# A change to a kernel

A Trainium2 kernel in raw Bass. Each change is traced through the code before it is run; then its result is given, and at the end why.

## The inputs

From the reference program:

~~~python
D_MODEL = 1024
BATCH = 1
SEQ = 2048
DEPTH = 1
CHUNK = 64
Q_BLOCK = 128
EPS = 1e-6
NEG_INF = -1e30
ATT_HEADS = 8
ATT_KV_HEADS = 2
ATT_HEAD_DIM = 64
ATT_Q_WIDTH = ATT_HEADS * ATT_HEAD_DIM
ATT_KV_WIDTH = ATT_KV_HEADS * ATT_HEAD_DIM
IDX_HEADS = 8
IDX_DIM = 32
TOPK_MAX = 256
ROPE_THETA = 500000.0
ROPE_FRACTION = 4
MLSTM_HEADS = 4
MLSTM_HEAD_DIM = 128
MLSTM_WIDTH = MLSTM_HEADS * MLSTM_HEAD_DIM
CONV_WIDTH = 4
N_GROUPS = 4
EXPERTS_PER_GROUP = 8
N_EXPERTS = N_GROUPS * EXPERTS_PER_GROUP
TOP_K_EXPERTS = 2
D_EXPERT = 512
MOE_BLOCK = 128
SPLIT_SIZES = (ATT_Q_WIDTH, ATT_KV_WIDTH, ATT_KV_WIDTH,
               IDX_HEADS * IDX_DIM, IDX_DIM, IDX_HEADS,
               MLSTM_WIDTH, MLSTM_WIDTH, MLSTM_WIDTH, MLSTM_WIDTH,
               MLSTM_HEADS, MLSTM_HEADS,
               D_MODEL, D_MODEL)
D_IN_PROJ = sum(SPLIT_SIZES)
kernel_name = 'hybrid_dsa_mlstm_hmoe_block'
~~~

The reference program's inputs, by name, type and shape:

~~~text
x: float32 [1, 2048, 1024]
positions: int32 [1, 2048]
g_norm_mix: float32 [1, 1024]
w_in: float32 [1, 1024, 5168]
g_q_att: float32 [1, 64]
g_k_att: float32 [1, 64]
w_conv_mlstm: float32 [1, 4, 1024]
b_conv_mlstm: float32 [1, 1024]
b_igate: float32 [1, 4]
b_fgate: float32 [1, 4]
g_norm_mlstm_out: float32 [1, 512]
w_proj_att: float32 [1, 512, 1024]
w_proj_mlstm: float32 [1, 512, 1024]
w_out: float32 [1, 1024, 1024]
g_norm_moe: float32 [1, 1024]
w_router_group: float32 [1, 1024, 4]
b_router_group: float32 [1, 4]
w_router_expert: float32 [1, 1024, 32]
b_router_expert: float32 [1, 32]
w_exp_gate: float32 [1, 32, 1024, 512]
w_exp_up: float32 [1, 32, 1024, 512]
w_exp_down: float32 [1, 32, 512, 1024]
~~~

## The kernel

This version passes the check below. Parts that the changes do not touch are left out, as marked.

~~~python
import math
from contextlib import ExitStack
import concourse.bass as bass
from concourse import mybir
import numpy as np
F32 = mybir.dt.float32
F32R = mybir.dt.float32r
BF16 = mybir.dt.bfloat16
I32 = mybir.dt.int32
U32 = mybir.dt.uint32
ALU = mybir.AluOpType
ACT = mybir.ActivationFunctionType
AX = mybir.AxisListType
P = 128
SEQ, DM = 2048, 1024
# ... lines 16 to 21 left out
AH, AKV, AD = 8, 2, 64
# ... lines 23 to 25 left out
MH, MD = 4, 128
# ... lines 27 to 43 left out
        self.eng, self.sem, self.done, self.at, self.k = eng, sem, 0, 0, 0
# ... lines 45 to 70 left out
        def sem(name):
            held.append(nc.alloc_semaphore(prefix + name))
            if name in first:
                nc.gpsimd.sem_inc(held[-1], START)
            return held[-1]
# ... lines 76 to 107 left out
def merge_and_output(pg, LG, BI, shared):
# ... lines 109 to 115 left out
    with ExitStack() as c:
        sb = lambda n, s, d=F32: c.enter_context(nc.sbuf_tensor("o_" + n, s, d))
        sem = pg.semaphores(c, "o_")
# ... lines 119 to 125 left out
        X, XT, SQ = sb("x", [P, 2, DM]), sb("xT", [P, KT, P]), sb("sq", [P, DM], BF16)
# ... lines 127 to 152 left out
        def _(sp):
# ... lines 154 to 177 left out
            def residual(t):
# ... lines 179 to 182 left out
                sp.dma_start(X[:, t % 2, :], i["x"][t * P:(t + 1) * P, :]).then_inc(x_in[t % 2], 16)
# ... lines 184 to 218 left out
        def _(pool):
# ... lines 220 to 225 left out
            for t in range(NT):
                rows, b = slice(t * P, (t + 1) * P), t % 2
                pool.wait_ge(x1_ok, t + 1)
                pool.dma_start(x1_d[rows, :], X[:, b, :]).then_inc(st1[b], 16)
# ... lines 230 to 235 left out
        def _(act):
# ... lines 237 to 266 left out
            def squares(t):
# ... lines 268 to 273 left out
                nc.scalar.activation(SQ[:, :], X[:, b, :], ACT.Square, accum_out=ss[:, b:b + 1]).then_inc(sq_ok, 1)
# ... lines 275 to 302 left out
        def _(dve):
# ... lines 304 to 345 left out
            def output(t):
# ... lines 347 to 349 left out
                v.scalar_tensor_tensor(out=X[:, b, :], in0=po[:, :], scalar=0.5, in1=X[:, b, :], op0=ALU.mult, op1=ALU.add).then_inc(x1_ok, 1)
# ... lines 351 to 355 left out
                v.scalar_tensor_tensor(out=XN[:, b, :], in0=X[:, b, :], scalar=rs[:, b:b + 1], in1=G[:, :],
# ... lines 357 to 391 left out
        def _(pe):
# ... lines 393 to 403 left out
            def transposes(t, z):
# ... lines 405 to 408 left out
                for k in range(4):
                    last = nc.tensor.transpose(pt[:, k, :], X[:, t % 2, (4 * z + k) * P:(4 * z + k + 1) * P], IDN[:, :])
# ... lines 411 to 450 left out
def route_and_experts(pg, LG, BI, shared):
# ... lines 452 to 455 left out
    with ExitStack() as c:
        sb = lambda n, s, d=F32: c.enter_context(nc.sbuf_tensor("e_" + n, s, d))
        sem = pg.semaphores(c, "e_", "y_ps ya_ok yv_ok")
# ... lines 459 to 463 left out
        TO, TOF, to, pad = sb("to", [P, NBLK], I32), sb("to_f", [P, NBLK]), sb("to_now", [P, 3], I32), sb("pad", [P, 1])
# ... lines 465 to 469 left out
        BE = sb("be", [1, LAST + 1], I32)
# ... lines 471 to 492 left out
        nb, be, bs, le, ef = sb("nb", [P, NE]), sb("blocks_end", [P, NE]), sb("bs", [P, 1, NE]), sb("le", [P, NE]), sb("ef", [P, 1])
# ... lines 494 to 520 left out
        def _(sp):
            def load_gate_up(e, cond, last=None):
                for u in range(KT):
                    if last is not None:
# ... lines 525 to 528 left out
            def load_down(e, cond, last=None):
                for k in range(KH):
                    if last is not None:
# ... lines 532 to 716 left out
        def _(act):
            act.wait_ge(ex_in, 1)
            nc.scalar.activation(ge, ge, ACT.Exp).then_inc(ex_ok, 1)
            act.wait_ge(ex_in, 2)
            nc.scalar.activation(xp[:, :, :], df[:, :, :], ACT.Exp).then_inc(ex_ok, 1)
# ... lines 722 to 733 left out
            def gate_up_weights(n, lo, hi, first=False):
                for u in range(lo, hi):
# ... lines 736 to 777 left out
        def _(dve):
# ... lines 779 to 789 left out
            def first_max(x, m, hot, pri, w):
                n = x.shape[2]
                s(v.tensor_reduce(m[:, :, 0], x, AX.X, ALU.max))
                s(v.tensor_tensor(pri, x, m.broadcast_to([P, NT, n]), ALU.is_equal))
                s(v.tensor_tensor(pri, pri, w.broadcast_to([P, NT, n]), ALU.mult))
                s(v.tensor_reduce(mt[:, :, 0], pri, AX.X, ALU.max))
# ... lines 796 to 800 left out
            s(v.tensor_reduce(il, sel.rearrange("p t g e -> p t e g"), AX.X, ALU.add))
# ... lines 802 to 806 left out
            s(v.tensor_reduce(gs[:, :, 0], ge, AX.X, ALU.add))
# ... lines 808 to 835 left out
            s(v.tensor_reduce(SLf[:, :, 0], T2.rearrange("p k t e -> p (k t) e"), AX.X, ALU.add))
# ... lines 837 to 871 left out
            def gate_up_weights(n, lo, hi):
                for u in range(lo, hi):
# ... lines 874 to 936 left out
def project_head(pg, h_hi, h_lo, w_raw, w_hi, w_lo):
    nc, i = pg.nc, pg.i
    proj = pg.dram("projT", (CT * P, SEQ))
    qh_d, kh_d = pg.dram("q_parts", (2, AH * AD, SEQ)), pg.dram("k_parts", (2, AKV * AD, SEQ))
# ... lines 941 to 944 left out
        sem = pg.semaphores(c)
        w_v = i["w_in"].rearrange("(k p) n -> p k n", p=P)
        head_operands(pg, c, sem, h_hi, h_lo, w_v, w_raw, w_hi, w_lo)
def head_operands(pg, c, sem, h_hi, h_lo, w_v, w_raw, w_hi, w_lo):
# ... lines 949 to 951 left out
    X, T1, T2, SQ = sb("x", [P, 3, 512]), sb("t1", [P, 2, 512]), sb("t2", [P, 512]), sb("sq", [P, 3, 512])
    HI, LO = sb("hi", [P, 2, 512], F32R), sb("lo", [P, 2, 512], F32R)
# ... lines 954 to 970 left out
    XT = 8
# ... lines 972 to 989 left out
    def _(sp):
        def load(m):
            tile = ORDER[m] if m < HEAD else m
            sp.wait_ge(wl_ok, m)
            sp.dma_start(w_raw[:, :, :], w_v[:, :, tile * P:(tile + 1) * P]).then_inc(w_in, 16)
        def store(u):
# ... lines 996 to 1002 left out
            for s, part in enumerate((HI, LO)):
# ... lines 1004 to 1007 left out
                elif tile == 4:
                    out = pg.d["k_parts"][s, :, cols(q)]
# ... lines 1010 to 1029 left out
        load(1)
        for t in range(XT, NT):
            tokens(t)
        for u in range(HUNITS + 3):
            if IDX <= u < KEY or PLAIN <= u < HUNITS:
                tile = ORDER[u // NCH]
                sp.wait_ge(x_ok, u + 1)
                sp.dma_start(proj[tile * P:(tile + 1) * P, cols(u % NCH)], X[:, u % 3, :]).then_inc(x_st[u % NCH], 16)
            if 3 <= u < PLAIN + 3:
                store(u - 3)
            if u % NCH == 2 and u // NCH + 2 < HEAD + READY:
                load(u // NCH + 2)
# ... lines 1042 to 1051 left out
    def _(pool):
# ... lines 1053 to 1068 left out
        for u in range(ROPED):
# ... lines 1070 to 1073 left out
            nc.gpsimd.tensor_tensor(T1[:, u % 2, :], X[:, u % 3, :], TAB[:, angle_table(u), cols(u % NCH)], ALU.mult).then_inc(t1_ok, 1)
    @block.tensor
    def _(pe):
# ... lines 1077 to 1107 left out
        def prepare(u):
# ... lines 1109 to 1111 left out
            if u < ROPED:
                if u >= 2:
                    pe.wait_ge(t2_ok, u - 1)
                nc.tensor.matmul(rot[:, u % 2, :], (turn_i if u < KEY else turn_a)[:, :], X[:, u % 3, :], start=True, stop=True).then_inc(rot_ok, 1)
# ... lines 1116 to 1118 left out
            elif u >= IDX:
                for t in range(4):
                    last = nc.tensor.transpose(aux[:, u % 2, t * P:(t + 1) * P], X[:, u % 3, t * P:(t + 1) * P], ident[:, :])
# ... lines 1122 to 1139 left out
    def _(act):
# ... lines 1141 to 1145 left out
        def take(u):
# ... lines 1147 to 1156 left out
            if KEY <= u < ROPED:
                g = 1 if u < KEY + NCH else 0
                nc.scalar.activation(X[:, u % 3, :], ps[:, u % 4, :], ACT.Identity, scale=gains[:, g:g + 1]).then_inc(x_ok, 1)
# ... lines 1160 to 1162 left out
            else:
                nc.scalar.copy(X[:, u % 3, :], ps[:, u % 4, :]).then_inc(x_ok, 1)
# ... lines 1165 to 1333 left out
SCORE_STEPS = [(n, h, lo, hi) for quad in QUADS for _, n in quad for h in range(IH) for lo, hi in pieces(n)]
AT_ONCE = 2 * KT
class Pace:
# ... lines 1337 to 1348 left out
    def total(self):
        for quad in QUADS:
            for _, n in quad:
                for h in range(IH):
                    for lo, hi in pieces(n):
                        self.score(hi - lo, h)
# ... lines 1355 to 1362 left out
def tail_and_index(pg, h_hi, h_lo, w_raw, w_hi, w_lo):
# ... lines 1364 to 1366 left out
    with ExitStack() as c:
        sb = lambda n, s, d=F32: c.enter_context(nc.sbuf_tensor("x_" + n, s, d))
        sem = pg.semaphores(c, "x_")
# ... lines 1370 to 1396 left out
        def _(sp):
            def load(m):
                at, w = cols(m)
                if m > READY:
                    sp.wait_ge(wl_ok, m - READY)
                sp.dma_start(w_raw[:, :, 0:w], w_v[:, :, at:at + w]).then_inc(w_in, 16)
# ... lines 1403 to 1409 left out
            for m in range(TAIL):
                store(NCH * m)
                store(NCH * m + 1)
                if m + 2 < TAIL:
                    load(m + 2)
# ... lines 1415 to 1419 left out
        def _(pool):
            def load(x):
                if x >= 2:
                    pool.wait_ge(z_ok, sum(IH * len(pieces(n)) for n in BLOCKS[:x - 1]))
                src = pg.d["iq_parts"].rearrange("s (h d) n -> s d h n", d=ID)
                for k in range(4):
                    pool.dma_start(IQ[k * ID:(k + 1) * ID, x % 2, :, :].bitcast(F32), src[k // 2, :, :, BLOCKS[x] * P:(BLOCKS[x] + 1) * P]
                                   ).then_inc(iq_in[x % 2], 16)
# ... lines 1428 to 1431 left out
            load(0)
            load(1)
            nc.gpsimd.memset(neg[:, :], NEG)
            nc.gpsimd.memset(onei[:, :], 1)
            for z in (cnt, need, thr):
                nc.gpsimd.memset(z[:, :], 1.0 if z is thr else 0.0)
# ... lines 1438 to 1441 left out
            for g, quad in enumerate(QUADS):
                for k in range(len(quad)):
                    if x + k + 2 < len(BLOCKS):
                        load(x + k + 2)
# ... lines 1446 to 1451 left out
        def _(pe):
# ... lines 1453 to 1472 left out
            def z(k):
                n, h, lo, hi = SCORE_STEPS[k]
                x = BLOCKS.index(n)
                if h == 0 and lo == 0:
# ... lines 1477 to 1479 left out
                for a in range(lo, hi, 512):
                    e = min(hi, a + 512)
                    last = nc.tensor.matmul(zp[:, k % 2, a - lo:e - lo], IQ[:, x % 2, h, :], IK[:, a:e], start=True, stop=True)
# ... lines 1483 to 1490 left out
            for quad in QUADS:
                for _, n in quad:
                    for h in range(IH):
                        for lo, hi in pieces(n):
                            pace.score(hi - lo, h)
# ... lines 1496 to 1509 left out
        def _(act):
# ... lines 1511 to 1530 left out
            def relu(k):
                n, h, lo, hi = SCORE_STEPS[k]
# ... lines 1533 to 1535 left out
                nc.scalar.activation(R[:, k % 2, 0:hi - lo], zp[:, k % 2, 0:hi - lo], ACT.Relu).then_inc(relu_ok, 1)
# ... lines 1537 to 1539 left out
            for g, quad in enumerate(QUADS):
                mine = [(j, n) for j, n in quad if j >= 2]
                act.wait_ge(m_ok, x)
                for _, n in quad:
                    for h in range(IH):
                        for lo, hi in pieces(n):
                            relu(k)
                            k += 1
                            pace.score(hi - lo, h)
# ... lines 1549 to 1575 left out
        def _(dve):
# ... lines 1577 to 1594 left out
            for g, quad in enumerate(QUADS):
                for j, n in quad:
# ... lines 1597 to 1599 left out
                    for h in range(IH):
                        for lo, hi in pieces(n):
                            acc, r = S[:, j, lo:hi], R[:, k % 2, 0:hi - lo]
# ... lines 1603 to 1610 left out
                            pace.score(hi - lo, h)
# ... lines 1612 to 1685 left out
def attend_and_recur(pg, shared):
# ... lines 1687 to 1689 left out
    sum_d, rec_d = pg.dram("exp_sums", (AH, SEQ)), pg.dram("inverse_sums", (AH, SEQ))
    NGRP = SEQ // 512
    RW = MH * NT
    m_d, wi_d, dec_d = pg.dram("m_neg_rows", (RW, P)), pg.dram("inter_rows", (RW, P)), pg.dram("decay_rows", (1, RW))
    end_d, car_d = pg.dram("chunk_ends", (RW, 2)), pg.dram("chunk_carry", (RW, 2))
    R4, E1, HALO = AH // AKV, MD + 1, CONV - 1
    KS_SCALE = MD ** -0.5
    AHEAD, RING = 4, 6
    STEPS = [(n, v) for n in range(NT) for v in range(AKV)]
    FIRST = [sum(n + 1 for n, _ in STEPS[:s]) for s in range(len(STEPS) + 1)]
    FLAT = FIRST[-1]
    at_nm, at_st, at = {0: 0}, {}, 1
    for s, (n, v) in enumerate(STEPS):
        for j in range(n + 1):
            at_st[s, j], at = at, at + 1
            if j == 0 and s + 1 < len(STEPS):
                at_nm[s + 1], at = at, at + 1
    def parts(n):
        return [(a, min(width(n), a + 512)) for a in range(0, width(n), 512)]
    LOG = [R4 * len(parts(n)) for n, _ in STEPS]
# ... lines 1710 to 1716 stand in the diff
    def unit_at(f, off):
        return UNITS_AT.index(f - off) if f - off in UNITS_AT else None
    LAG = 4
    V_AT = (3, 28, 60)
    SPLIT_AT = (8, 40, 80)
    def sums(d, g):
        return d[:, g * 512:(g + 1) * 512].rearrange("h (a b) -> h a b", b=32)
    def ended(f, off):
        return FIRST.index(f - off) - 1 if f - off in FIRST[1:] else None
    with ExitStack() as c:
        sb = lambda n, s, d=F32: c.enter_context(nc.sbuf_tensor("t_" + n, s, d))
        sem = pg.semaphores(c, "t_")
        idb, mxp = sb("ident_b", [P, P], BF16), sb("max_part", [P, 2, R4, 4])
        KS, K2 = sb("k", [P, AKV, SEQ], F32R), sb("k_shift", [P, AKV, SEQ], F32R)
        Q, Q2 = sb("q", [P, 4, AH, P], F32R), sb("q_shift", [P, 4, AH, P], F32R)
        MB = shared[:, 0:4096].bitcast(BF16).rearrange("p (s n) -> p s n", s=4)
        X, MN, WI = sb("m_X", [P, 2, 4, MH, P]), sb("m_MN", [P, 2, MH, P]), sb("m_WI", [P, 2, MH, P])
        units = [shared[:, lo:lo + n * w].rearrange("p (b w) -> p b w", b=n) for lo, n, w in ((4096, 3, 512), (5632, 2, 512), (6656, 3, HALO + 512))]
        CY, YM, GN = units[0], sb("m_Y", [P, 2, MH, P]), sb("m_gain", [P, MH, MD])
        OU, DEC = sb("out", [AD + 1, 2, R4, P]), sb("m_DEC", [P, MH, NT])
# ... lines 1737 to 1740 left out
        idf = sb("ident", [P, P])
        junk = sb("junk", [P, 2, 512], BF16)
        nmx = sb("neg_max", [P, RING, R4])
        PT = sb("probT", [P, 4, 512])
# ... lines 1745 to 1747 left out
        B2 = c.enter_context(nc.psum_tensor("t_B2", [P, 2, 512], F32))
        sum_in, rec_ok, rec_st = sem("sum_in"), sem("rec_ok"), sem("rec_st")
        gF, gI, ge, gl, gb, gd, gc, gM = (sb("g_" + n, [RW, P]) for n in ("F", "I", "e", "l", "b", "d", "cm", "M"))
        gW = sb("g_W", [RW, 4, P])
        bi, bf, one = (sb("g_" + n, [RW, 1]) for n in ("bi", "bf", "one"))
        ends, car, gx, gdec = sb("g_ends", [RW, 2]), sb("g_car", [RW, 2]), sb("g_x", [RW, 1]), sb("g_dec", [RW, 1])
        E4, C4, C2 = sb("g_E4", [MH, NT, 2]), sb("g_C4", [MH, NT + 1]), sb("g_C2", [MH, NT, 2])
        COL = sb("g_cols", [P, 4, MH, NT])
        U, TH = units[2], units[1]
        wt, bt = sb("v_w", [P, CONV, 2 * MH]), sb("v_b", [P, 2 * MH])
        CAUS = sb("m_caus", [P, P])
        QW, AR, MP, KW, T1, T2 = (sb("m_" + n, [P, MH, P]) for n in ("QW", "AR", "PT", "KW", "T1", "T2"))
        SQ = T2
        VO, CN, N1 = (sb("m_" + n, [P, MH, E1]) for n in ("VO", "CN", "N1"))
        den, rec, ss, ms, rs, sc = (sb("m_" + n, [P, MH]) for n in ("den", "rec", "ss", "ms", "rs", "sc"))
        inv = sb("m_powers", [P, 2, MH])
        SUM = sb("sums", [P, NGRP - 1, 32])
        hv = lambda z: z.rearrange("p (a b) n -> p a b n", b=2)
        wide = B2[:, :, :].rearrange("p a (b n) -> p a b n", b=2)[:, :, :, 0:E1]
        setup, idf_ok, idb_ok, row_ok = (sem(n) for n in ("setup", "idf_ok", "idb_ok", "row_ok"))
        k_in = [sem(f"k_in{q}") for q in range(NKC)]
        v_in = [sem(f"v_in{q}") for q in range(NKC)]
        q_in, q2_in = ([sem(f"{z}_in{b}") for b in range(4)] for z in ("q", "q_high"))
        k2_in = [sem(f"k_high_in{q}") for q in range(NKC)]
        mk_in = [sem(f"mask_in{b}") for b in range(4)]
        y_st = [sem(f"y_stored{b}") for b in range(2)]
        mk_set, l_ok, mx_ok, nm_ok, d_ok, st_ok, p_ok, ph_ok, pl_ok, pv_ok, ou_ok, vh_ok, vl_ok = (sem(n) for n in (
            "mask_set", "l_ok", "mx_ok", "nm_ok", "d_ok", "st_ok", "p_ok", "p_hi_ok", "p_lo_ok", "pv_ok", "out_ok", "v_hi_ok", "v_lo_ok"))
        g_w, g_ex, g_tr, g_ev, g_dma, own_s = (sem("g_" + n) for n in ("w", "ex", "tr", "ev", "dma", "own"))
        ss_ok, sc_ok, own_g = sem("m_ss_ok"), sem("m_scale_ok"), sem("own_g")
        g_in, c_in, taps = pg.sw_sem("t_g_in"), pg.sw_sem("t_u_in"), sem("u_taps_ok")
        u_in = [sem(f"u_in{b}") for b in range(3)]
        c_st = [sem(f"u_stored{b}") for b in range(3)]
        pad, y0_ok, tap_ok, th_ok, cy_ok = (sem("u_" + n) for n in ("pad", "y0_ok", "tap_ok", "th_ok", "out_ok"))
        x_in = [sem(f"m_x_in{b}") for b in range(2)]
        r_in = [sem(f"m_rows_in{b}") for b in range(2)]
        ym_st = [sem(f"m_stored{b}") for b in range(2)]
        (m_in, m_set, qw_ok, ar_ok, e_ok, s_ps, mp_ok, kw_ok, v_ps, vo_ok, n_ps, n1_ok, sq_ok, cs_ok, u_ps, cn_ok, t1_ok, h_ok, yt_ps, ym_ok) = (
            sem("m_" + n) for n in ("in", "set", "qw_ok", "ar_ok", "e_ok", "s_ps", "pt_ok", "kw_ok", "v_ps", "v_ok", "n_ps", "n1_ok", "sq_ok",
                                    "scaled_ok", "u_ps", "cn_ok", "t1_ok", "h_ok", "y_ps", "ym_ok"))
        block = c.enter_context(nc.Block())
        def queries(n):
            return pg.d["q_parts"].rearrange("s (h d) n -> s d h n", d=AD)[:, :, :, n * P:(n + 1) * P]
        def mask_loads(n):
            return 16 * (n // 4 if n % 4 < 2 else n // 4 + 1)
        def units_before(b, j):
            return len([k for k in range(j) if k % 3 == b])
        @block.sync
        def _(sp):
            def load(n):
                src = queries(n)
                for k in range(2):
                    sp.dma_start(Q[k * AD:(k + 1) * AD, n % 4, :, :].bitcast(F32), src[0]).then_inc(q_in[n % 4], 16)
                sp.dma_start(Q2[0:AD, n % 4, :, :].bitcast(F32), src[1]).then_inc(q2_in[n % 4], 16)
                if n >= 2:
                    sp.dma_start(MB[:, n % 4, 0:width(n)], pg.d["mask"][n][:, 0:width(n)]).then_inc(mk_in[n % 4], 16)
            def load_unit(j):
# ... lines 1805 to 1807 left out
                lo = max(0, q * 512 - HALO)
                sp.dma_start(U[:, b, HALO - (q * 512 - lo):HALO + 512], pg.d["projT"][C_MQK + m * P:C_MQK + (m + 1) * P, lo:(q + 1) * 512]
# ... lines 1810 to 1814 left out
            def load_chunk(k):
                b, at = k % 2, slice(k * P, (k + 1) * P)
                if k >= 2:
                    sp.wait_ge(ym_ok, k - 1)
                for z, row in ((2, C_MV), (3, C_MO)):
                    sp.dma_start(X[:, b, z, :, :], pg.d["projT"][row:row + MH * MD, at].rearrange("(h p) n -> p h n", p=P)).then_inc(x_in[b], 16)
            def load_convolved(k):
                b, at = k % 2, slice(k * P, (k + 1) * P)
                for s in range(3):
                    sp.wait_ge(c_st[s], 16 * units_before(s, 2 * MH * (k // 4 + 1)))
                for z in range(2):
                    sp.dma_start(X[:, b, z, :, :], qk_d[z * MH:(z + 1) * MH, :, at].rearrange("h p n -> p h n")).then_inc(x_in[b], 16)
            def load_rows(k):
                b = k % 2
                if k >= 2:
                    sp.wait_ge(ar_ok, k - 1)
                    sp.wait_ge(qw_ok, k - 1)
                for to, rows in ((MN, m_d), (WI, wi_d)):
                    sp.dma_start(to[:, b, :, :], rows.rearrange("(h c) n -> c h n", c=NT)[k].partition_broadcast(P)).then_inc(r_in[b], 16)
            def load_keys(q):
                part = slice(q * 512, (q + 1) * 512)
                keys = pg.d["k_parts"].rearrange("s (v d) n -> s d v n", d=AD)[:, :, :, part]
                for k in range(2):
                    sp.dma_start(KS[k * AD:(k + 1) * AD, :, part].bitcast(F32), keys[k]).then_inc(k_in[q], 16)
                sp.dma_start(K2[0:AD, :, part].bitcast(F32), keys[0]).then_inc(k2_in[q], 16)
            def load_values(q):
# ... lines 1841 to 1849 stand in the diff
            load(3)
            load_keys(1)
            sp.dma_start(GN[:, :, :].rearrange("p h n -> p (h n)"), i["g_norm_mlstm_out"].partition_broadcast(P)).then_inc(m_in, 16)
            def side(f):
                if f in (28, 60):
                    load_keys(2 + f // 60)
                if f in V_AT:
                    load_values(V_AT.index(f) + 1)
                if f == 4:
                    sp.wait_ge(g_w, 1)
                    sp.dma_start(end_d, ends[:, :]).then_inc(g_dma, 16)
                if f == 6:
                    sp.wait_ge(g_dma, 16)
                    sp.dma_start(E4[:, :, :], end_d.rearrange("(h c) k -> h c k", c=NT)).then_inc(g_dma, 16)
                if f == 9:
                    sp.wait_ge(g_w, 2)
                    sp.dma_start(car_d.rearrange("(h c) k -> h c k", c=NT), C2[:, :, :]).then_inc(g_dma, 16)
                if f == 11:
                    sp.wait_ge(g_dma, 48)
                    sp.dma_start(car[:, :], car_d).then_inc(g_dma, 16)
# ... lines 1870 to 1878 left out
                j = unit_at(f, 4)
                if j is not None:
                    store_unit(j)
                    if j + 3 < len(UNITS_AT):
                        load_unit(j + 3)
                k = chunk_at(f, -13)
                if k and k > 1:
                    load_chunk(k)
                k = chunk_at(f, -11)
                if k and k > 1:
                    load_convolved(k)
                k = chunk_at(f, -24)
                if k and k > 1:
                    load_rows(k)
                if f == CHUNK0 - 11:
                    load_rows(0)
                if f == CHUNK0 - 9:
                    load_chunk(0)
                if f == CHUNK0 - 6:
                    load_convolved(0)
                if f == CHUNK0 - 3:
# ... lines 1900 to 1902 left out
                k = chunk_at(f, 18)
                if k is not None:
                    sp.wait_ge(ym_ok, k + 1)
                    sp.dma_start(ym_d[:, :, k * P:(k + 1) * P], YM[:, k % 2, :, :]).then_inc(ym_st[k % 2], 16)
            def merge_operands(f, steps):
                stored = len([k for k in range(NT) if CHUNK0 + PERIOD * k + 18 < f])
# ... lines 1909 to 1911 left out
                for b in range(3):
                    sp.wait_ge(c_st[b], 16 * units_before(b, len(UNITS_AT)))
# ... lines 1914 to 1928 left out
            for f in range(FLAT + 20):
                s = ended(f, 1)
                if s is not None and STEPS[s][1] == 1 and STEPS[s][0] + 4 < NT:
                    n = STEPS[s][0]
                    sp.wait_ge(st_ok, at_st[s, n] + 1)
                    load(n + 4)
                if s is not None and STEPS[s] == (NT - 2, 1):
# ... lines 1936 to 1938 left out
                if s is not None:
# ... lines 1940 to 1955 left out
        def _(pool):
# ... lines 1957 to 1966 left out
            identity(nc, pool, idf[:, :], idf_ok)
            pool.wait_ge(idb_ok, 2)
            pool.wait_ge(idf_ok, 2)
# ... lines 1970 to 1979 left out
            own(g.memset(K2[AD:AD + 1, :, 0:512].bitcast(F32), 1.0))
            g.memset(VH[:, :, :, AD:AD + 1].bitcast(F32), 1.0).then_inc(row_ok, 1)
            def diagonal(s):
# ... lines 1983 to 1985 left out
                for h in range(R4):
                    last = g.tensor_scalar(D[:, s % RING, h, :], idf[:, :], nmx[:, s % RING, h:h + 1], None, ALU.mult)
# ... lines 1988 to 1991 left out
            def side(f):
                if f in SPLIT_AT:
                    values_low(SPLIT_AT.index(f) + 1)
                k = chunk_at(f, -3)
                if k is not None:
# ... lines 1997 to 2000 left out
                    g.tensor_tensor(QW[:, :, :], X[:, k % 2, 0], WI[:, k % 2], ALU.mult).then_inc(qw_ok, 1)
                k = chunk_at(f, -6)
                if k is not None:
                    pool.wait_ge(r_in[k % 2], 32 * (k // 2 + 1))
                    if k:
                        pool.wait_ge(mp_ok, k)
                    g.tensor_tensor(AR[:, :, :], MN[:, k % 2], CAUS[:, :].unsqueeze(1).broadcast_to([P, MH, P]), ALU.add).then_inc(ar_ok, 1)
                k = chunk_at(f, 7)
                if k is not None:
                    pool.wait_ge(n_ps, k + 1)
                    if k:
                        pool.wait_ge(cn_ok, k)
                    else:
                        pool.wait_ge(m_in, 32)
                    g.tensor_tensor(CN[:, :, :], CN[:, :, :], DEC[:, :, k:k + 1].broadcast_to([P, MH, E1]), ALU.mult).then_inc(cs_ok, 1)
                k = chunk_at(f, 9)
                if k is not None:
                    pool.wait_ge(ss_ok, k + 1)
                    if k:
                        pool.wait_ge(t1_ok, k)
                    small(g.tensor_tensor(rec[:, :], den[:, :], inv[:, 0, :], ALU.pow))
                    small(g.tensor_tensor(ms[:, :], ss[:, :], rec[:, :], ALU.mult))
                    small(g.tensor_tensor(ms[:, :], ms[:, :], rec[:, :], ALU.mult))
# ... lines 2024 to 2030 stand in the diff
                        pool.wait_ge(yt_ps, k)
                    g.tensor_tensor(T2[:, :, :], T1[:, :, :], GN[:, :, :], ALU.mult).then_inc(h_ok, 1)
            pool.wait_ge(row_ok, 1)
            for s in range(AHEAD):
                diagonal(s)
            values_low(0)
            pool.wait_ge(vl_ok, 1)
            pool.wait_ge(d_ok, AHEAD)
            g.memset(K2[AD:AD + 1, :, 512:SEQ].bitcast(F32), 1.0).then_inc(row_ok, 1)
            pool.wait_ge(row_ok, 2)
            own(g.memset(CAUS[:, :], 0.0))
            own(g.affine_select(out=CAUS[:, :], in_=CAUS[:, :], compare_op=ALU.is_ge, fill=NEG, base=0,
                                pattern=[[1, P]], channel_multiplier=-1))
            g.memset(inv[:, 0, :], -1.0)
            g.memset(inv[:, 1, :], -0.5)
            g.memset(VO[:, :, MD:E1], 1.0)
            g.memset(CN[:, :, :], 0.0).then_inc(m_set, 1)
            pool.wait_ge(m_set, 1)
            for s, (n, v) in enumerate(STEPS):
                for j in range(n + 1):
                    side(FIRST[s] + j)
                if s + AHEAD < len(STEPS):
                    diagonal(s + AHEAD)
            for f in range(FLAT, FLAT + 20):
                side(f)
        @block.tensor
        def _(pe):
            made = 0
            def logits(s, x):
                n, v = STEPS[s]
                h, (lo, hi) = v * R4 + x // len(parts(n)), parts(n)[x % len(parts(n))]
                if x == 0 and v == 0:
# ... lines 2063 to 2068 stand in the diff
            def shift_row(s):
                u = at_nm[s]
                pe.wait_ge(d_ok, s + 1)
                if u >= 2:
                    pe.wait_ge(p_ok, u - 1)
                nc.tensor.matmul(ST[:, u % 2, :], ROW[:, :], D[:, s % RING, :, :].rearrange("p h n -> p (h n)"),
                                 start=True, stop=True).then_inc(st_ok, 1)
            def logits_t(s, j):
                n, v = STEPS[s]
                u = at_st[s, j]
                if j == 0:
                    pe.wait_ge(p_ok, at_nm[s] + 1)
                    if v == 0:
                        if n >= 2:
                            pe.wait_ge(mk_in[n % 4], mask_loads(n))
                        else:
                            pe.wait_ge(mk_set, 1)
                pe.wait_ge(p_ok, u - 1)
                if n == j == 4 and v == 0:
                    pe.wait_ge(row_ok, 2)
                o = ST[:, u % 2, :]
                keys = slice(j * P, (j + 1) * P)
                nc.tensor.matmul(o, KS[:, v, keys], Q[:, n % 4, v * R4:(v + 1) * R4, :], start=True, stop=False)
                nc.tensor.matmul(o, MB[:, n % 4, keys], idb[:, :].unsqueeze(1).broadcast_to([P, R4, P]), start=False, stop=False)
                if v == 0 and j == 0:
                    pe.wait_ge(q2_in[n % 4], 16 * (n // 4 + 1))
                if v == 0 and n == j and j % 4 == 0:
                    pe.wait_ge(k2_in[j // 4], 16)
                nc.tensor.matmul(o, K2[0:AD + 1, v, keys], Q2[0:AD + 1, n % 4, v * R4:(v + 1) * R4, :], start=False, stop=True).then_inc(st_ok, 1)
# ... lines 2098 to 2109 left out
            def side(f):
                if f == 17:
                    pe.wait_ge(g_w, 3)
                    pe.wait_ge(g_ex, 6)
                    for z in range(4):
                        last = nc.tensor.transpose(B2[:, 0, z * RW:(z + 1) * RW], gW[:, z, :], idf[0:RW, 0:RW])
                    last.then_inc(g_tr, 1)
                k = chunk_at(f, 15)
                if k is not None:
                    pe.wait_ge(h_ok, k + 1)
                    pe.wait_ge(cn_ok, k + 1)
                    for h in range(MH):
                        last = nc.tensor.transpose(B2[:, 1, h * P:(h + 1) * P], T2[:, h, :], idf[:, :])
                    last.then_inc(yt_ps, 1)
                k = chunk_at(f, 0)
                if k is not None:
                    pe.wait_ge(x_in[k % 2], 64 * (k // 2 + 1))
                    if k:
                        pe.wait_ge(cn_ok, k)
                    else:
                        pe.wait_ge(g_ev, 1)
# ... lines 2131 to 2149 stand in the diff
                    pe.wait_ge(vo_ok, k + 1)
                    pe.wait_ge(qw_ok, k + 1)
                    pe.wait_ge(m_set, 1)
                    for h in range(MH):
                        o = wide[:, h // 2, h % 2, :]
                        nc.tensor.matmul(o, QW[:, h, :], CN[:, h, :], start=True, stop=False)
                        last = nc.tensor.matmul(o, MP[:, h, :], VO[:, h, :], start=False, stop=True)
                    last.then_inc(n_ps, 1)
                k = chunk_at(f, 9)
                if k is not None:
                    pe.wait_ge(n1_ok, k + 1)
                    for h in range(MH):
                        last = nc.tensor.matmul(wide[:, h // 2, h % 2, :], KW[:, h, :], VO[:, h, :], start=True, stop=True)
                    last.then_inc(u_ps, 1)
            for s in range(AHEAD):
                for x in range(LOG[s]):
                    logits(s, x)
                    made += 1
            pe.wait_ge(row_ok, 1)
            pe.wait_ge(idb_ok, 2)
# ... lines 2170 to 2189 left out
        def _(act):
            a = nc.scalar
            def shift_row(s):
                n, v = STEPS[s]
                act.wait_ge(st_ok, at_nm[s] + 1)
                a.copy(Q2[AD:P, n % 4, v * R4:(v + 1) * R4, :],
                       ST[AD:P, at_nm[s] % 2, :].rearrange("p (h n) -> p h n", n=P)).then_inc(p_ok, 1)
            def side(f):
                if f == 1:
                    act.wait_ge(setup, 1)
                    act.wait_ge(own_s, 2)
                    a.activation(ge[:, :], gl[:, :], ACT.Exp, scale=-1.0).then_inc(g_ex, 1)
                    act.wait_ge(g_ex, 1)
                    a.activation(gl[:, :], ge[:, :], ACT.Ln, bias=one[:, :]).then_inc(g_ex, 1)
                if f == 15:
                    act.wait_ge(g_w, 3)
                    for z in range(1, 4):
                        a.activation(gW[:, z, :], gW[:, z, :], ACT.Exp).then_inc(g_ex, 1)
                    a.activation(gdec[:, :], gdec[:, :], ACT.Exp).then_inc(g_ex, 1)
                j = unit_at(f, 0)
                if j is not None:
                    m, b = j % (2 * MH), j % 3
                    if j == 0:
                        act.wait_ge(pad, 1)
                        act.wait_ge(taps, 1)
                    act.wait_ge(u_in[b], 16 * (j // 3 + 1))
# ... lines 2216 to 2222 stand in the diff
                        act.wait_ge(cy_ok, j - 1)
                    a.activation(TH[:, j % 2, :], CY[:, j % 3, :], ACT.Tanh).then_inc(th_ok, 1)
                k = chunk_at(f, -3)
                if k is not None:
                    act.wait_ge(ar_ok, k + 1)
                    act.wait_ge(g_ev, 1)
                    for h in range(MH):
                        last = a.activation(AR[:, h, :], AR[:, h, :], ACT.Exp, bias=COL[:, 0, h, k:k + 1])
                    last.then_inc(e_ok, 1)
                    act.wait_ge(x_in[k % 2], 64 * (k // 2 + 1))
                    a.activation(X[:, k % 2, 3], X[:, k % 2, 3], ACT.Tanh, scale=0.5).then_inc(e_ok, 1)
                k = chunk_at(f, 4)
                if k is not None:
                    act.wait_ge(v_ps, k + 1)
                    act.wait_ge(m_set, 1)
                    if k:
                        act.wait_ge(u_ps, k)
                    a.copy(VO[:, :, 0:MD], B2[:, 0, :].rearrange("p (h n) -> p h n", n=P)).then_inc(vo_ok, 1)
                k = chunk_at(f, 7)
                if k is not None:
# ... lines 2243 to 2245 left out
                    a.copy(hv(N1[:, :, :]), wide).then_inc(n1_ok, 1)
                    act.wait_ge(n1_ok, k + 1)
                    a.activation(den[:, :], N1[:, :, MD], ACT.Abs).then_inc(sq_ok, 1)
                    if k:
                        act.wait_ge(yt_ps, k)
                    a.activation(SQ[:, :, :], N1[:, :, 0:MD], ACT.Square).then_inc(sq_ok, 1)
            for k in range(2):
                act.dma_start(Q[k * AD:(k + 1) * AD, 0, :, :].bitcast(F32), queries(0)[0]).then_inc(q_in[0], 16)
            act.dma_start(Q2[0:AD, 0, :, :].bitcast(F32), queries(0)[1]).then_inc(q2_in[0], 16)
            def values_high(q):
                act.wait_ge(v_in[q], 16)
                a.copy(VH[:, 4 * q:4 * q + 4, :, 0:AD], VR[:, :, :, :]).then_inc(vh_ok, 1)
            def probabilities_high(s, j):
                f = FIRST[s] + j
                act.wait_ge(p_ok, at_st[s, j] + 1)
                if f >= LAG + 1:
                    act.wait_ge(pv_ok, f - LAG)
                a.copy(PH[:, f % (LAG + 1), :], PT[:, f % 4, :]).then_inc(ph_ok, 1)
            def out(s):
                act.wait_ge(pv_ok, FIRST[s + 1])
                if s >= 2:
                    act.wait_ge(y_st[s % 2], 48 * (s // 2))
                a.copy(OU[:, s % 2, :, :], O[0:AD + 1, :, :]).then_inc(ou_ok, 1)
            shift_row(0)
            values_high(0)
            for s, (n, v) in enumerate(STEPS):
                for j in range(n + 1):
                    u, f = at_st[s, j], FIRST[s] + j
                    if ended(f, LAG) is not None:
                        out(ended(f, LAG))
                    act.wait_ge(st_ok, u + 1)
                    if f >= 4:
                        act.wait_ge(pl_ok, f - 3)
                    a.activation(PT[:, f % 4, :], ST[:, u % 2, :], ACT.Exp).then_inc(p_ok, 1)
                    if j == 0 and s + 1 < len(STEPS):
                        shift_row(s + 1)
                    probabilities_high(s, j)
                    if f in SPLIT_AT:
                        values_high(SPLIT_AT.index(f) + 1)
                    side(f)
            for f in range(FLAT, FLAT + 20):
                if ended(f, LAG) is not None:
                    out(ended(f, LAG))
                side(f)
        @block.vector
        def _(dve):
# ... lines 2292 to 2294 left out
            def maximum(s, x, seen):
# ... lines 2296 to 2302 left out
                lo, hi = parts(n)[p]
# ... lines 2304 to 2306 left out
                v_.tensor_tensor_reduce(junk[:, seen % 2, 0:hi - lo], L[:, seen % 3, 0:hi - lo], MB[:, n % 4, lo:hi], 1.0, -3e38,
                                        ALU.add, ALU.max, mxp[:, s % 2, h, p:p + 1]).then_inc(mx_ok, 1)
            def probabilities_low(f):
# ... lines 2310 to 2312 left out
                v_.tensor_tensor(PL[:, f % (LAG - 1), :], PT[:, f % 4, :], PH[:, f % (LAG + 1), :].bitcast(F32), ALU.subtract).then_inc(pl_ok, 1)
            def negated(s, seen):
                dve.wait_ge(mx_ok, seen)
                v_.tensor_reduce(nmx[:, s % RING, :], mxp[:, s % 2, :, 0:len(parts(STEPS[s][0]))], AX.X, ALU.max, negate=True).then_inc(nm_ok, 1)
            def side(f):
# ... lines 2318 to 2342 left out
                    own(v_.tensor_tensor(gx[:, :], ends[:, 0:1], car[:, 1:2], ALU.subtract))
                    v_.tensor_tensor(gdec[:, :], gx[:, :], car[:, 0:1], ALU.add)
                    v_.tensor_scalar(gW[:, 3, :], gd[:, :], gx[:, :], None, ALU.add)
                    v_.tensor_scalar(gW[:, 1, :], gM[:, :], -1.0, car[:, 0:1], ALU.mult, ALU.add)
                    own(v_.tensor_tensor(gW[:, 2, :], gb[:, :], gM[:, :], ALU.add))
                    v_.tensor_scalar(gW[:, 2, :], gW[:, 2, :], -1.0, None, ALU.mult)
                    v_.tensor_copy(gW[:, 0, :], gd[:, :])
                    v_.tensor_scalar(gM[:, :], gM[:, :], -1.0, None, ALU.mult).then_inc(g_w, 1)
                if f == 18:
                    dve.wait_ge(g_tr, 1)
                    v_.tensor_copy(COL[:, :, :, :].rearrange("p k h c -> p (k h c)"), B2[:, 0, 0:4 * RW]).then_inc(g_ev, 1)
                    dve.wait_ge(m_in, 16)
                    own(v_.tensor_scalar(GN[:, :, :], GN[:, :, :], 0.5 * MD ** 0.5, None, ALU.mult))
                j = unit_at(f, 0)
                if j is not None:
                    m, b = j % (2 * MH), j % 3
                    dve.wait_ge(y0_ok, j + 1)
                    for t in range(1, CONV):
                        ins = v_.scalar_tensor_tensor(out=CY[:, b, :], in0=U[:, b, t:t + 512], scalar=wt[:, t, m:m + 1], in1=CY[:, b, :],
                                                      op0=ALU.mult, op1=ALU.add)
# ... lines 2363 to 2369 stand in the diff
                                            op0=ALU.add, op1=ALU.mult).then_inc(cy_ok, 1)
                k = chunk_at(f, 1)
                if k is not None:
                    dve.wait_ge(s_ps, 2 * k + 1)
                    dve.wait_ge(e_ok, 2 * k + 1)
                    if k:
                        dve.wait_ge(u_ps, k)
                    v_.scalar_tensor_tensor(out=MP[:, :, :], in0=B2[:, 0, :].rearrange("p (h n) -> p h n", n=P), scalar=KS_SCALE, in1=AR[:, :, :],
                                            op0=ALU.mult, op1=ALU.mult).then_inc(mp_ok, 1)
                k = chunk_at(f, 16)
                if k is not None:
                    dve.wait_ge(yt_ps, k + 1)
                    dve.wait_ge(e_ok, 2 * k + 2)
                    if k >= 2:
# ... lines 2384 to 2390 stand in the diff
                        dve.wait_ge(u_ps, k)
                    v_.scalar_tensor_tensor(out=KW[:, :, :], in0=B2[:, 1, :].rearrange("p (h n) -> p h n", n=P), scalar=KS_SCALE,
                                            in1=COL[:, 3, :, k:k + 1].broadcast_to([P, MH, P]), op0=ALU.mult, op1=ALU.mult).then_inc(kw_ok, 1)
                k = chunk_at(f, 8)
                if k is not None:
                    dve.wait_ge(sq_ok, 2 * k + 2)
                    if k:
# ... lines 2398 to 2404 stand in the diff
                        dve.wait_ge(h_ok, k)
                    v_.tensor_tensor(T1[:, :, :], N1[:, :, 0:MD], sc[:, :].unsqueeze(2).broadcast_to([P, MH, MD]), ALU.mult).then_inc(t1_ok, 1)
                k = chunk_at(f, 10)
                if k is not None:
                    dve.wait_ge(cs_ok, k + 1)
                    dve.wait_ge(u_ps, k + 1)
                    v_.tensor_tensor(hv(CN[:, :, :]), hv(CN[:, :, :]), wide, ALU.add).then_inc(cn_ok, 1)
            for s in range(AHEAD):
                for x in range(LOG[s]):
                    maximum(s, x, seen)
                    seen += 1
                negated(s, seen)
            for s, (n, v) in enumerate(STEPS):
                x = 0
                for j in range(n + 1):
                    if FIRST[s] + j > 1:
                        probabilities_low(FIRST[s] + j - 2)
                    while x < due(s, j):
                        maximum(s + AHEAD, x, seen)
                        seen, x = seen + 1, x + 1
# ... lines 2425 to 2434 left out
def build(nc, ins, out):
    pg = Prog(nc, ins)
    pg.out = out
# ... lines 2438 to 2445 left out
    with ExitStack() as c:
        shared = c.enter_context(nc.sbuf_tensor("shared", [P, 2 * 4096 + 16], F32))
        pg.early = {n: nc.alloc_semaphore("early_" + n) for n in ("p", "inverse", *(f"y{k}" for k in range(8)))}
        attend_and_recur(pg, shared)
        LG, BI = c.enter_context(nc.sbuf_tensor("logits", [P, NT, NG + NE], F32)), c.enter_context(nc.sbuf_tensor("router_bias", [P, 1, NG + NE], F32))
        c.enter_context(nc.sbuf_tensor("to_512_bytes", [P, 104], F32))
# ... lines 2452 to 2465 left out
~~~

## The check

Each version is built for the chip and then run in the instruction-level simulator with its race detector on. The run must end, and the outputs must be finite and agree with the reference within bounds. A version can fail by a data race, a semaphore race, a deadlock, NaN or inf, wrong values, a read of memory that it has not written, or a refusal by the build. The simulator fills memory that was never written with NaN and refuses most reads of bytes that still belong to an earlier tile. The race detector takes semaphore waits and drains, with what follows from them, as order. Queue order serves between TensorE's matmuls and transposes, except in the row-tile case below; on another engine it does not order a compute instruction's write after an earlier compute instruction's read, whatever the distance. It also counts as data races, when nothing orders them, two engines on one PSUM bank and 32-partition quadrant, reads included; two matmuls from different row tiles of one tiling mode into one bank and quadrant; and two Pool instructions in which different Q7 cores both read or both write the same 16 partitions, the cores being counted from each operand's start partition. A wait on an engine's compute instruction covers its earlier compute instructions. Most reads of SBUF or PSUM bytes last written under another tensor's name are refused, padding included.

## Change 1, to the kernel above

~~~diff
--- before.py
+++ after.py
@@ -1710,7 +1710,7 @@
     def due(s, j):
         return LOG[s + AHEAD] * (j + 1) // (STEPS[s][0] + 1) if s + AHEAD < len(STEPS) else 0
     CHUNK0, PERIOD, NKC = 32, 15, 4
-    UNITS_AT = [1 + 5 * m // 2 if q == 0 else CHUNK0 + 4 * PERIOD * (q - 1) - 11 + 7 * m for q in range(4) for m in range(2 * MH)]
+    UNITS_AT = [1 + 5 * m // 2 if q == 0 else CHUNK0 + 4 * PERIOD * (q - 1) + PERIOD * (m // 2 - 1) + (6, 13)[m % 2] for q in range(4) for m in range(2 * MH)]
     def chunk_at(f, off):
         c, r = divmod(f - CHUNK0 - off, PERIOD)
         return c if r == 0 and 0 <= c < NT else None
@@ -1841,9 +1841,16 @@
                 if q:
                     sp.wait_ge(vl_ok, q)
                 sp.dma_start(VR[:, :, :, :], pg.d["v"][:, 4 * q:4 * q + 4]).then_inc(v_in[q], 16)
-            load_keys(0)
-            load_values(0)
-            load(1)
+            keys = pg.d["k_parts"].rearrange("s (v d) n -> s d v n", d=AD)[:, :, :, 0:512]
+            for lo in (0, 256):
+                for k in range(2):
+                    sp.dma_start(KS[k * AD:(k + 1) * AD, :, lo:lo + 256].bitcast(F32), keys[k][:, :, lo:lo + 256]).then_inc(k_in[0], 16)
+                if lo == 0:
+                    for k in range(2):
+                        sp.dma_start(Q[k * AD:(k + 1) * AD, 1, :, :].bitcast(F32), queries(1)[0]).then_inc(q_in[1], 16)
+                    sp.dma_start(K2[0:AD, :, 0:512].bitcast(F32), keys[0]).then_inc(k2_in[0], 16)
+                    sp.dma_start(Q2[0:AD, 1, :, :].bitcast(F32), queries(1)[1]).then_inc(q2_in[1], 16)
+                    load_values(0)
             load(2)
             for j in range(3):
                 load_unit(j)
@@ -2024,7 +2031,7 @@
                     small(g.tensor_scalar(ms[:, :], ms[:, :], MD * EPS, None, ALU.add))
                     small(g.tensor_tensor(rs[:, :], ms[:, :], inv[:, 1, :], ALU.pow))
                     g.tensor_tensor(sc[:, :], rec[:, :], rs[:, :], ALU.mult).then_inc(sc_ok, 1)
-                k = chunk_at(f, 11)
+                k = chunk_at(f, 12)
                 if k is not None:
                     pool.wait_ge(t1_ok, k + 1)
                     if k:
@@ -2063,6 +2070,8 @@
                     pe.wait_ge(q_in[n % 4], 32 * (n // 4 + 1))
                 if n == lo // P and v == 0:
                     pe.wait_ge(k_in[lo // 512], 32)
+                if n == 2 and x == 0 and v == 0:
+                    pe.wait_ge(k_in[0], 64)
                 if made >= 3:
                     pe.wait_ge(mx_ok, made - 2)
                 nc.tensor.matmul(L[:, made % 3, 0:hi - lo], Q[:, n % 4, h, :], KS[:, v, lo:hi], start=True, stop=True).then_inc(l_ok, 1)
@@ -2131,19 +2140,17 @@
                     for h in range(MH):
                         last = nc.tensor.matmul(B2[:, 0, h * P:(h + 1) * P], X[:, k % 2, 1, h, :], X[:, k % 2, 0, h, :], start=True, stop=True)
                     last.then_inc(s_ps, 1)
-                k = chunk_at(f, 2)
-                if k is not None:
-                    if k:
-                        pe.wait_ge(ym_ok, k)
-                    for h in range(MH):
-                        last = nc.tensor.transpose(B2[:, 1, h * P:(h + 1) * P], X[:, k % 2, 1, h, :], idf[:, :])
-                    last.then_inc(s_ps, 1)
                 k = chunk_at(f, 3)
                 if k is not None:
                     pe.wait_ge(mp_ok, k + 1)
                     for h in range(MH):
                         last = nc.tensor.transpose(B2[:, 0, h * P:(h + 1) * P], X[:, k % 2, 2, h, :], idf[:, :])
                     last.then_inc(v_ps, 1)
+                    if k:
+                        pe.wait_ge(ym_ok, k)
+                    for h in range(MH):
+                        last = nc.tensor.transpose(B2[:, 1, h * P:(h + 1) * P], X[:, k % 2, 1, h, :], idf[:, :])
+                    last.then_inc(s_ps, 1)
                 k = chunk_at(f, 6)
                 if k is not None:
                     pe.wait_ge(kw_ok, k + 1)
@@ -2216,7 +2223,7 @@
                     if j >= 3:
                         act.wait_ge(c_st[b], 16 * (j // 3))
                     a.activation(CY[:, b, :], U[:, b, 0:512], ACT.Identity, scale=wt[:, 0, m:m + 1], bias=bt[:, m:m + 1]).then_inc(y0_ok, 1)
-                j = unit_at(f, 1)
+                j = unit_at(f, 2)
                 if j is not None:
                     act.wait_ge(tap_ok, j + 1)
                     if j >= 2:
@@ -2363,7 +2370,7 @@
                         if t < CONV - 1:
                             own(ins)
                     ins.then_inc(tap_ok, 1)
-                j = unit_at(f, 2)
+                j = unit_at(f, 3)
                 if j is not None:
                     dve.wait_ge(th_ok, j + 1)
                     v_.scalar_tensor_tensor(out=CY[:, j % 3, :], in0=TH[:, j % 2, :], scalar=1.0, in1=CY[:, j % 3, :],
@@ -2384,7 +2391,7 @@
                         dve.wait_ge(ym_st[k % 2], 16 * (k // 2))
                     v_.scalar_tensor_tensor(out=YM[:, k % 2, :, :], in0=X[:, k % 2, 3], scalar=1.0, in1=B2[:, 1, :].rearrange("p (h n) -> p h n", n=P),
                                             op0=ALU.add, op1=ALU.mult).then_inc(ym_ok, 1)
-                k = chunk_at(f, 3)
+                k = chunk_at(f, 4)
                 if k is not None:
                     dve.wait_ge(s_ps, 2 * k + 2)
                     if k:
@@ -2398,7 +2405,7 @@
                         dve.wait_ge(sc_ok, k)
                     v_.tensor_tensor(den[:, :], den[:, :], COL[:, 2, :, k], ALU.max)
                     v_.tensor_reduce(ss[:, :], SQ[:, :, :], AX.X, ALU.add).then_inc(ss_ok, 1)
-                k = chunk_at(f, 10)
+                k = chunk_at(f, 11)
                 if k is not None:
                     dve.wait_ge(sc_ok, k + 1)
                     if k:
~~~

### Trace

1. The diff, in order.
 - `UNITS_AT`: new slots for convolution units with q ≥ 1 (U, CY, TH, `c_st`).
 - sp preload: `load_keys(0)`, `load_values(0)` and `load(1)` become split DMAs. KS columns 0:512 go in two halves, four DMAs on `k_in[0]`; Q, Q2, K2 and VR sit between the halves.
 - pool: T2 product moves from offset 11 to 12 (`h_ok`).
 - pe `logits`: adds `k_in[0] >= 64` at n = 2, x = 0, v = 0.
 - pe `side`: key transposes into B2 bank 1 move from offset 2 to the end of offset 3 (`s_ps`).
 - act: Tanh of units moves from offset 1 to 2 (`th_ok`).
 - dve: unit product 2 to 3 (`cy_ok`), KW 3 to 4 (`kw_ok`), T1 10 to 11 (`t1_ok`).

2. Schedule of units. For q = 0 the slots are 1, 3, 6, 8, 11, 13, 16, 18. For q = 1 the new formula gives 32 + 15·(m//2 − 1) + 6 or 13: 23, 30, 38, 45, 53, 60, 68, 75. For q = 2 it starts at 83, and q = 3 ends at 32 + 120 + 30 + 13 = 195. The list stays strictly increasing with 32 entries, so `UNITS_AT.index` has no duplicate.

3. Are convolved chunks loaded after their units are stored? Chunk 4 uses `load_convolved` at 32 + 60 − 11 = 81 and waits for units 0 to 15. Unit 15 is at 75, and sp reaches `store_unit` at 79. Chunk 12 loads at 32 + 180 − 11 = 201, while unit 31 is stored at 199. For chunk 0 the load is at 26 and unit 7 is stored at 22. sp therefore issues each needed store before the wait that needs it. Unit 16 (slot 83) is stored at 87, after the wait at 81, so that count is not met early.

4. Unit ring with the later offsets. Unit 3 is at f = 8, where act waits `c_st[0] >= 16`; unit 0 has its product at dve f = 4 and store at sp f = 5. Tanh of unit 2 is at act f = 8 and needs `cy_ok` 1, made at dve f = 4. Tanh of unit 0 at f = 3 needs `tap_ok` 1 from dve f = 1. All producers stand earlier in their queues, so no cycle is formed. The last unit ends at 199, below FLAT = 272.

5. B2 bank 1. The moved transposes still wait `ym_ok >= k`, so YM of chunk k−1 has read the bank. For k = 1, YM of chunk 0 is at dve offset 16, f = 48; pe reaches the transposes at f = 50. Before them pe waits `mp_ok`, and dve issues MP at f = 48 ahead of YM. YM needs `yt_ps` 1, which pe makes at offset 15, f = 47. No circular wait appears.

6. `s_ps` numbers: the QK matmuls still make 2k+1 at offset 0 and the key transposes 2k+2 at offset 3. One engine raises both, and matmuls complete in order. dve KW at offset 4 waits 2k+2; the next transposes overwrite bank 1 only after later waits. The `wide` matmuls at offset 6 wait `kw_ok` and `vo_ok`, so KW and the VO copy have read both banks. That place closes.

7. T1 and T2. pool makes `sc_ok` at offset 9; dve T1 at 11 waits it; pool T2 at 12 waits `t1_ok`; pe at 15 waits `h_ok`. Pool at offset 9 of the next chunk waits `t1_ok >= k`, already made. The order of producers is unchanged, with slack.

8. The preload. Shapes: `keys[k]` is [64, 2, 512] and its slice [64, 2, 256] matches `KS[k * AD:(k + 1) * AD, :, lo:lo + 256]`. The totals for Q, Q2 and K2 match the former `load(1)` and `load_keys(0)`: `q_in[1]` 32, `q2_in[1]` 16, `k2_in[0]` 16. `load` adds a mask only for n ≥ 2, so dropping it for n = 1 loses nothing. The new `k_in[0]` total is 64 instead of 32.

9. Who waits on `k_in[0]`? In `logits`, the line `if n == lo // P and v == 0: pe.wait_ge(k_in[lo // 512], 32)` fires at n = 0, lo = 0. The matmul behind it reads KS columns 0:128 on all 128 partitions, so it needs both DMAs of the first half. For n = 1 the columns reach 256. For n = 2, `width` must reach 384, and the new wait for 64 covers both halves. The full wait is sound; the first one is in question.

10. Can 32 be reached by something else? sp issues lo = 0, k = 0 (+16); lo = 0, k = 1 (+16); then Q, Q, K2, Q2, VR; then lo = 256, k = 0 (+16) and k = 1 (+16). No `sp.wait_ge` stands between: `load_values(0)` waits `vl_ok` only `if q:`, and q is 0. So all four increments to `k_in[0]` can be in flight together. Does queue order separate them? The Trainium skill, "DMA: Bandwidth & Descriptors", states that completion is not FIFO per issuing engine, and that two DMAs in flight on one semaphore let a wait pass on a later DMA's increments. So 32 can be, for instance, lo = 0, k = 0 plus lo = 256, k = 0, with partitions 64 to 127 of columns 0:128 still unwritten.

11. Did the earlier code share this? There `load_keys(0)` made exactly 32 on `k_in[0]` and no other DMA raised it, so 32 was the full count. `q_in`, `x_in` and `r_in` likewise are per buffer, with visible waits before reuse. The change introduces an intermediate wait value on a semaphore with further unordered increments. In data terms the same hole leaves the first-half writes unordered with the n = 0 matmuls, a secondary data race.

12. Could a pe wait order the second half after the first wait? sp does not wait on any pe event before issuing lo = 256; the following `load(2)` and `load_unit` come later. Nothing closes it.

13. Weighing: the rescheduling in steps 2 to 7 closes on printed waits. The split of `k_in[0]` leaves the wait for 32 satisfiable by different increments, on every schedule of the detector's order graph. The unordered KS read is its consequence and ranks next. The forecast is a semaphore race, on `k_in[0]`.

Verdict before the run: it fails with a semaphore race (chance of passing: 9 in 100).

### Result

The version failed with a semaphore race.

~~~text
SemaphoreRace: SP (I-11066) increments semaphore 121:t_k_in0 from 32 to 48 and is not ordered after PE (I-12346)'s wait for it >= 32, which can be met by SP (I-11059) (incremented it to 16), SP (I-11060) (incremented it to 32) and also by SP (I-11060) (incremented it to 32) and this update: on hardware the wait may pass after either.
~~~

## Trying a fix

Step 10 found it: I-11059 and I-11060 are the `lo = 0` copies (to 16, 32), and I-11066, the first `lo = 256` copy (32 to 48), can satisfy PE's wait I-12346 for 32 instead. The second half needs its own semaphore, awaited in full.

~~~diff
--- before.py
+++ after.py
@@ -1767,4 +1767,5 @@
         setup, idf_ok, idb_ok, row_ok = (sem(n) for n in ("setup", "idf_ok", "idb_ok", "row_ok"))
         k_in = [sem(f"k_in{q}") for q in range(NKC)]
+        k_late = sem("k_late_in")
         v_in = [sem(f"v_in{q}") for q in range(NKC)]
         q_in, q2_in = ([sem(f"{z}_in{b}") for b in range(4)] for z in ("q", "q_high"))
@@ -1845,5 +1846,5 @@
             for lo in (0, 256):
                 for k in range(2):
-                    sp.dma_start(KS[k * AD:(k + 1) * AD, :, lo:lo + 256].bitcast(F32), keys[k][:, :, lo:lo + 256]).then_inc(k_in[0], 16)
+                    sp.dma_start(KS[k * AD:(k + 1) * AD, :, lo:lo + 256].bitcast(F32), keys[k][:, :, lo:lo + 256]).then_inc(k_late if lo else k_in[0], 16)
                 if lo == 0:
                     for k in range(2):
@@ -2072,5 +2073,5 @@
                     pe.wait_ge(k_in[lo // 512], 32)
                 if n == 2 and x == 0 and v == 0:
-                    pe.wait_ge(k_in[0], 64)
+                    pe.wait_ge(k_late, 32)
                 if made >= 3:
                     pe.wait_ge(mx_ok, made - 2)
~~~

`k_in[0]` now ends at 32 and `k_late` at 32, so each PE wait demands both of its DMAs and no others. Later key reads follow the n = 2 wait in PE order. One more semaphore is needed, which likely fits. The remaining risk is a fault in the moved convolution and chunk slots, partly resting on left-out waits, that the first race hid; the printed waits appear to close there. Chance of passing: 85 in 100.

The patched version passed the check.

The pass confirms that two full counts of 32 close the race and that the added semaphore builds; the patched version was not run on a chip. The patch cures the fault and adds no order between the halves: sp still issues them without a wait, and the n = 2 wait keeps its place. The moved slots and the preload passed together, so no hunk is proven alone. In the patched version the detector reported this slip at no other wait, those on left-out lines included.

## Why change 1 failed

A wait for at least a count must not be meetable by an increment that it does not mean. An uncounted increment is safe when it is ordered after the wait, or after the increments that the wait counted; the second half's was ordered after neither. Before the change, 32 was the full count of `k_in[0]`, so no other increment could stand in.

A chip would be exposed too: the Trainium skill's DMA page says completion is not FIFO per issuing engine, and reports stale reads on trn2 when two in-flight DMAs share a semaphore.

The trace in hindsight. The forecast was right, by the real cause, and step 10 decided it. Its example pairs the k = 0 copies of both halves; the message names another mixed pair, and both are possible. The column ends in step 9 (128, 256 and 384) rest on `width`, whose definition is left out; the waits inside the unit stores of steps 3 and 4 are left out too. The pass settles, for the simulator, the moved offsets of steps 2 to 7, which the patched version keeps. The secondary data race of step 11 was not reported; the patched version does not have it, since 32 is again the full count on `k_in[0]`.

To carry over. When several DMAs raise one semaphore, as the parts of a split load do here, check each wait for less than the total: unless something orders the later DMAs after that wait, or after the increments it counts, their increments can meet it in place of the ones it means.
